# A change to a kernel

A Trainium2 kernel in raw Bass. Each change is traced through the code before it is run; then its result is given, and at the end why.

## The inputs

From the reference program:

~~~python
D_MODEL = 1024
BATCH = 1
SEQ = 256
DEPTH = 2
HEAD_DIM = 64
MLA_HEADS = D_MODEL // 2 // HEAD_DIM
MLA_NOPE = 64
MLA_ROPE = 32
MLA_QK = MLA_NOPE + MLA_ROPE
MLA_V = HEAD_DIM
Q_LORA = 3 * D_MODEL // 8
KV_LORA = D_MODEL // 4
ROPE_THETA = 10000.0
Q_BLOCK = 128
DIL_HEADS = D_MODEL // 2 // HEAD_DIM
DIL_HD = HEAD_DIM
DIL_PATTERNS = ((128, 1), (512, 4), (2048, 16))
DIL_Q_BLOCK = 64
N_BUCKETS = 32
MAX_DIST = 1024
MIX_WIDTH = MLA_HEADS * MLA_V + DIL_HEADS * DIL_HD
IN_SPLITS = (Q_LORA, KV_LORA, MLA_ROPE, DIL_HEADS * DIL_HD, DIL_HEADS * DIL_HD, DIL_HEADS * DIL_HD)
IN_WIDTH = sum(IN_SPLITS)
D_FF = 2816
CONV_W = 3
EPS = 1e-6
GRID_W = 64
CTX_LEN = 256
ATTN_W = D_MODEL // 2
N_Q_HEADS = ATTN_W // HEAD_DIM
N_KV_HEADS = max(1, N_Q_HEADS // 4)
GQA_GROUP = N_Q_HEADS // N_KV_HEADS
KV_W = N_KV_HEADS * HEAD_DIM
ROPE_AXIS_DIM = HEAD_DIM // 2
FOURIER_W = D_MODEL // 4
FOURIER_GROUPS = 4
FOURIER_GROUP_DIM = FOURIER_W // FOURIER_GROUPS
HYENA_BANDS = 16
def setup_inputs(seed=0):
    out = dict(first_inputs(seed))
    for name, value in second_inputs(seed + 1).items():
        if name != "x":
            out[name + "_2"] = value
    return out
def setup_inputs(seed=0):
    import zlib
    import numpy as np
    out = dict(_drawn_inputs(seed))
    spreads = {}
    factors = {'attn_norm': 7.655,
     'g_cq': 8.0,
     'g_ckv': 8.0,
     'g_mla_q': 8.0,
     'g_mla_k': 8.0,
     'g_dil_q': 8.0,
     'g_dil_k': 8.0,
     'conv_b': 5.238,
     'g_pre_mix_2': 3.54,
     'g_post_mix_2': 16.594,
     'g_post_ffn_2': 20.339,
     'g_q_2': 8.0,
     'g_k_2': 8.0,
     'b_hy_conv_2': 30.431,
     'hy_b1_2': 6.263,
     'hy_fr1_2': 8.0,
     'hy_b2_2': 4.174,
     'hy_fr2_2': 8.0,
     'b_ffn_conv_2': 7.129,
     'g_pre_ffn_2': 3.62}
    for name, (base, spread) in spreads.items():
        noise = np.random.default_rng([zlib.crc32(name.encode()), seed]).standard_normal(out[name].shape)
        drawn = base * np.exp(spread * noise) if base else spread * noise
        out[name] = jnp.asarray(drawn.astype(out[name].dtype))
    for name, factor in factors.items():
        out[name] = (out[name] * factor).astype(out[name].dtype)
    return out
~~~

## The kernel

This version passes the check below. Parts that the changes do not touch are left out, as marked.

~~~python
from contextlib import ExitStack
import numpy as np
import concourse.bass as bass
from concourse import mybir
F32 = mybir.dt.float32
I32 = mybir.dt.int32
FR = mybir.dt.float32r
ALU = mybir.AluOpType
ACT = mybir.ActivationFunctionType
AX_X = mybir.AxisListType.X
P = 128
SEQ, D, L = 256, 1024, 2
KD = D // P
NT = SEQ // P
HEADS, HD, MQK, ROPE = 8, 64, 96, 32
# ... lines 16 to 83 left out
    row, col = np.repeat(np.arange(4), 64), np.tile(np.arange(64), 4)
# ... lines 85 to 89 left out
def build(nc, A, out, known):
    ctx = ExitStack()
    def sb(name, shape, dt=F32):
        return ctx.enter_context(nc.sbuf_tensor(name, shape, dt))
    def sem(name):
        return ctx.enter_context(nc.semaphore(name))
    with ctx:
# ... lines 97 to 105 left out
        scr = sb("scr", [P, 9 * 512])
# ... lines 107 to 109 left out
        mx = sb("mx", [P, 16])
        den = sb("den", [P, 16])
        rden = sb("rden", [P, 16])
# ... lines 113 to 125 left out
        gq2 = sb("gq2", [P, L, 2, HD])
        cs2 = sb("cs2", [P, 2, NT, 32])
        def w_at(off, *shape):
            n = int(np.prod(shape))
            v = W[:, off:off + n]
            names = "abcde"[:len(shape)]
            return v.rearrange("p (%s) -> p %s" % (" ".join(names), " ".join(names)),
                               **{c: s for c, s in zip(names[:-1], shape[:-1])}) if len(shape) > 1 else v
# ... lines 134 to 141 left out
        stage = w_at(8192, NGRP, P)
        toep = w_at(0, HEADS, TOEP)
        rcs = w_at(3072, 2, NT, 16)
# ... lines 145 to 150 stand in the diff
        dT = w_at(14464, 8, SEQ)
        act1 = w_at(11648, NJ, SEQ)
        sqd = w_at(14464, 8, SEQ)
# ... lines 154 to 157 left out
        foud = w_at(3072, 2, P)
        KFL = [w_at(3328 + 1024 * l, 2, 2, HYW) for l in range(L)]
        gg = w_at(5376, 2, D)
# ... lines 161 to 166 stand in the diff
        sqb = w_at(T0 + 7168, 4, 10, HD)
        act2 = w_at(T0, NJ, 512)
        mixo = w_at(T0, 4, D)
        raw_h = w_at(T0 + 4096, 2, KD, P)
# ... lines 171 to 179 left out
        V_full = sem("V_full")
        V_free = sem("V_free")
        S_full = sem("S_full")
        S_free = sem("S_free")
# ... lines 184 to 188 left out
        exp_done = sem("exp_done")
# ... lines 190 to 199 left out
        ident_in = sem("ident_in")
        latent_norm = sem("latent_norm")
        mla_heads = sem("mla_heads")
# ... lines 203 to 209 stand in the diff
        rows_in = sem("rows_in")
        rows_normalised = sem("rows_normalised")
        silu_done = sem("silu_done")
# ... lines 213 to 218 left out
        vector_step = sem("vector_step")
        x_in = sem("x_in")
        SEM = {"act_split": act_split, "feat_high": feat_high, "feat_split": feat_split, "piece_high": piece_high,
               "piece_split": piece_split, "V_full": V_full, "V_free": V_free, "S_full": S_full, "S_free": S_free, "block2_in":
               block2_in, "centre_tap": centre_tap, "cond_silu": cond_silu, "dil_heads": dil_heads,
               "exp_done": exp_done, "ffn_act": ffn_act, "filter_abs": filter_abs, "filter_ready":
               filter_ready, "gain1_in": gain1_in, "gate_diag": gate_diag, "gqa_heads": gqa_heads,
# ... lines 226 to 232 stand in the diff
               "table_out": table_out, "table_spread": table_spread, "vector_step": vector_step, "x_in":
               x_in}
        FULL = {"V": V_full, "S": S_full}
        FREE = {"V": V_free, "S": S_free}
# ... lines 237 to 240 left out
        def mark(cat, *key, by=1):
            count[cat] = count.get(cat, 0) + by
            marks[(cat,) + key] = count[cat]
            if cat in ("V_free", "S_free"):
                marks[(cat,) + key] = marks[("n", cat[0]) + key] + 1
            return by
        def at(cat, *key):
            return known.get((cat,) + key, 1)
        def bank(kind, *key):
            n = known.get(("n", kind) + key, 0)
            return (PSV if kind == "V" else PSS)[:, n % 4, :]
# ... lines 252 to 256 left out
        def sc(i):
            return S2[:, (i % 2) * 512:(i % 2) * 512 + 512]
        def probs(i):
            return S2[:, 1024 + (i % 3) * 512:1536 + (i % 3) * 512]
        def pT(i):
            return S2[:, 2560 + (i % 4) * 512:3072 + (i % 4) * 512]
        def cbuf(i):
            return S2[:, (i % 8) * 512:(i % 8) * 512 + 512]
        def col(name, k, rows=P):
# ... lines 266 to 349 left out
        def slot_view(i):
            kin, n, _ = chunks[i]
# ... lines 352 to 383 left out
        diag = w_at(T0 + 9984, KD, P)
# ... lines 385 to 391 left out
        def units_block1():
            u = []
            for h in range(8):
                r = slice(64 * (h % 2), 64 * (h % 2) + 64)
# ... lines 396 to 408 stand in the diff
            for t in range(NT):
                for h in range(8):
                    g = h // 4
# ... lines 412 to 427 stand in the diff
        SQD = float(np.sqrt(D))
        FILTER_AT = {2 * (5 * l + p) + 1: (l, p) for l in range(L) for p in range(5)}
        def size(ap):
            n = 1
# ... lines 432 to 437 stand in the diff
            nth = {"V": 0, "S": 0}
            chunk_n = [0]
            piece_n = [0]
# ... lines 441 to 448 left out
            def mm(o, a, b, start=True, stop=True):
                return pe.matmul(o, a, b, start=start, stop=stop, skip_group_check=True)
# ... lines 451 to 477 left out
            def transposes(kind, key, pairs, rows=P):
                b = open_(kind, *key)
                for k, (src, cols) in enumerate(pairs):
                    ins = pe.transpose(b[0:src.shape[-1], cols], src, ident[0:rows, 0:rows])
                    if k < len(pairs) - 1:
                        settle(ins)
                ins.then_inc(FULL[kind], mark(kind + "_full", *key))
# ... lines 485 to 519 left out
            def project_split(tiles, ns, key, kinds="VS", off=0, tail=False):
                banks = [(t, kinds[t % 2], open_(kinds[t % 2], *key, t), n) for t, n in zip(tiles, ns)]
                for bank_, q, w in piece_order(banks, KD // 2, tail):
                    t, kind, b, n = bank_
                    for k in range(2):
                        c = slice(off + t * P, off + (t + 1) * P)
# ... lines 526 to 529 left out
            def tile_split(ntok, *key):
                w = piece()
                b = open_("V", *key)
                for k in range(KD):
                    ins = mm3(b[:, 0:ntok], (w[0][:, k, :], w[1][:, k, :]), (hH[:, k, 0:ntok], hL[:, k, 0:ntok]), k == 0, k == KD - 1)
                ins.then_inc(V_full, mark("V_full", *key))
# ... lines 536 to 542 stand in the diff
                        pe.wait_ge(V_free, at("V_free", ph, "qkT", 1, 2))
                        pe.wait_ge(S_free, at("S_free", ph, "qkT", 1, 3))
                    if i < n:
                        u = units[i]
                        kind = "V" if u["bias"] is not None else "S"
                        b = open_(kind, ph, "score", i)
                        for k, (q, ky, cols) in enumerate(u["scores"]):
# ... lines 550 to 570 stand in the diff
                for i in range(len(cs) + 1 if cs else 0):
                    modulation_step(l, cs, i)
            def modulation_step(l, cs, i):
# ... lines 574 to 576 left out
                if i < len(cs):
                    b = open_("V", "modrow", l, cs[i])
                    for h in range(2):
                        w = chunk()
                        for k in range(4):
                            ins = mm(b[32 * k:32 * k + 32, :], csil[:, 4 * h + k, :], w[:, k, :], h == 0, h == 1)
# ... lines 583 to 595 left out
            def hyena_filter(l, part):
                ph = ("filter", l)
                hw1, hw2, hw3 = hws[l]
                if part == 0:
                    pe.wait_ge(block2_in, at("block2_in", "all"))
                    mm(open_("V", ph, "h1")[0:64, 0:SEQ], hw1, zt).then_inc(V_full, mark("V_full", ph, "h1"))
                if part == 1:
                    pe.wait_ge(sine_done, at("sine_done", ph, 1))
                    mm(open_("V", ph, "h2")[0:64, 0:SEQ], hw2, h1[0:64, :]).then_inc(V_full, mark("V_full", ph, "h2"))
                if part == 2:
                    pe.wait_ge(sine_done, at("sine_done", ph, 2))
                    for t in range(NT):
                        mm(open_("V", ph, "h3", t), h2[0:64, t * P:(t + 1) * P], hw3).then_inc(V_full, mark("V_full", ph, "h3", t))
# ... lines 609 to 637 left out
            for l in range(L):
# ... lines 639 to 654 left out
                for base, kin, n in ((0, 3, 384), (3, 2, 512)):
                    pe.wait_ge(V_free, at("V_free", ph, "lat", base, 0))
                    pe.wait_ge(S_free, at("S_free", ph, "lat", base, 1))
# ... lines 658 to 665 left out
                if l == 0:
                    pe.wait_ge(table_spread, at("table_spread", "all"))
                    for h in range(HEADS):
                        src = bands[0][:, h, :] if h < 5 else bands[5][:, h - 5, :]
                        ins = mm(open_("VS"[h % 2], "band", h)[:, 0:TOEP], flip, src)
# ... lines 671 to 673 left out
                for t in range(NT):
                    for g in range(2):
                        transposes("VS"[g], (ph, "dT", t, g),
                                   [(dqk[:, t, 8 * g + 2 * k:8 * g + 2 * k + 2, :].rearrange("p a b -> p (a b)"),
                                     slice(k * P, k * P + P)) for k in range(4)])
                def mla_transposes(t):
                    pe.wait_ge(mla_heads, at("mla_heads", ph))
                    for g in range(4):
                        transposes("VS"[g % 2], (ph, "qkT", t, g), [(qk[:, t, 4 * g + k, :], slice(k * P, k * P + P)) for k in range(4)])
# ... lines 683 to 689 stand in the diff
                have_features(ph + ("ffn",), range(NT))
                ffn(ph, SEQ, range(NT), act1)
            for l in range(L):
# ... lines 693 to 696 left out
                def gate_rows(which):
                    for v in range(nt // 2):
                        pe.wait_ge(gate_diag, at("gate_diag", ph, which, v))
                        for h in range(2):
                            b = open_("V", ph, "gate", which, v, h)
                            for k in range(4):
                                ins = mm(b[:, k * P:(k + 1) * P], ones[:, :], diag[:, 4 * h + k, :])
# ... lines 704 to 712 left out
                for s in range(nt // 2):
# ... lines 714 to 718 left out
                    pe.wait_ge(S_free, at("S_free", ph, "fl", s, 1))
# ... lines 720 to 723 left out
                    pe.wait_ge(S_free, at("S_free", ph, "fd", s))
# ... lines 725 to 748 left out
                for t in range(4):
                    if t < nt:
                        transposes("V", (ph, "bqT", t), [(bqk[:, t, 2 * k:2 * k + 2, :].rearrange("p a b -> p (a b)"),
                                                          slice(k * P, k * P + P)) for k in range(4)])
                    transposes("S", (ph, "bkT", t), [(bqk[:, t, 8:10, :].rearrange("p a b -> p (a b)"), slice(0, P))])
# ... lines 754 to 760 stand in the diff
                to_features(ph + ("ffn",), range(nt), 1, MOD2[l]["ffn"])
                gate_rows(1)
                have_features(ph + ("ffn",), range(nt))
                ffn(ph, ntok, range(nt), act2)
                modulation(1, MOD2[l]["end"])
        def parameter_rows(eng, half):
            eng.wait_ge(ones_written, at("ones_written", "all"))
            n = 0
            for name, rows in COLS:
                dims = " ".join("abc"[:len(A[name].shape)])
                w = 64 if name in HALF else P
                src = A[name].rearrange(f"{dims} -> ({dims})").rearrange("(r n) -> r n", n=w)
                r = 0
                while r < rows:
                    g, p0 = divmod(COL[name] + r, P)
                    k = min(rows - r, P - p0)
                    for c in range(0, P, w):
                        n += 1
                        if n % 2 == half:
                            eng.dma_start(stage[p0:p0 + k, g, c:c + w], src[r:r + k, :]).then_inc(rows_in, mark("rows_in", "all", by=16))
                    r += k
        @block.sync
        def _(sp):
# ... lines 784 to 787 left out
            for i, (kin, n, parts) in enumerate(chunks):
# ... lines 789 to 795 left out
                for (ks, cs), src in parts:
                    sp.dma_start(v[:, ks, cs], src).then_inc(loaded[i % SLOTS], 16)
# ... lines 798 to 823 left out
        def _(gp):
# ... lines 825 to 871 left out
            gp.wait_ge(residual_updated, at("residual_updated", ("b2", L - 1), "ffn", 1))
            for t in range(NT):
                load(out[0, t * P:(t + 1) * P, :], xs[:, t, :], "out_stored", "all")
            gp.wait_ge(out_stored, at("out_stored", "all"))
        @block.vector
        def _(v):
            steps = [0]
            newest = [x_in, at("x_in", "all")]
            def step():
                steps[0] += 1
                mark("vector_step", steps[0])
                return 1
            def told(cat, *key):
                by = mark(cat, *key)
                newest[0], newest[1] = SEM[cat], marks[(cat,) + key]
                return by
            def wrap(x, k, r):
                v.tensor_scalar(k, x, INV2PI, MAGIC, ALU.mult, ALU.add).then_inc(vector_step, step())
                v.wait_ge(vector_step, steps[0])
                v.tensor_scalar(k, k, MAGIC, None, ALU.subtract).then_inc(vector_step, step())
                v.wait_ge(vector_step, steps[0])
                src = x
                for c in (C1, C2, C3):
                    v.scalar_tensor_tensor(r, k, -c, src, ALU.mult, ALU.add).then_inc(vector_step, step())
                    v.wait_ge(vector_step, steps[0])
                    src = r
                return v.tensor_scalar(r, r, PI_IN, -PI_IN, ALU.min, ALU.max)
            def rms(dst, sums, n, scale=None):
# ... lines 900 to 904 left out
                v.tensor_scalar(x, sums, n * EPS, None, ALU.add).then_inc(vector_step, step())
                v.wait_ge(vector_step, steps[0])
                v.tensor_scalar(t.bitcast(I32), x.bitcast(I32), 1, None, ALU.logical_shift_right).then_inc(vector_step, step())
                v.wait_ge(vector_step, steps[0])
                v.tensor_scalar(y.bitcast(I32), t.bitcast(I32), -1.0, 1597463007.0, ALU.mult, ALU.add).then_inc(vector_step, step())
                v.wait_ge(vector_step, steps[0])
                for _ in range(3):
                    v.tensor_tensor(t, y, y, ALU.mult).then_inc(vector_step, step())
                    v.wait_ge(vector_step, steps[0])
                    v.scalar_tensor_tensor(t, t, -0.5, x, ALU.mult, ALU.mult).then_inc(vector_step, step())
                    v.wait_ge(vector_step, steps[0])
                    v.scalar_tensor_tensor(y, t, 1.5, y, ALU.add, ALU.mult).then_inc(vector_step, step())
                    v.wait_ge(vector_step, steps[0])
                if scale is not None:
                    v.tensor_scalar(dst, dst, scale, None, ALU.mult).then_inc(vector_step, step())
# ... lines 920 to 929 left out
            def split_out(dst, src, cat, *key):
                k, c = dst
                v.tensor_copy(hH[:, k, c], src).then_inc(vector_step, step())
                v.wait_ge(vector_step, steps[0])
                return v.tensor_tensor(hL[:, k, c], src, hH[:, k, c].bitcast(F32), ALU.subtract).then_inc(SEM[cat], told(cat, *key))
            def to_features(ph, tiles, gain, shift=None, mod=(0, ()), before=None):
                tiles = list(tiles)
                for i in range(len(tiles) + 2):
# ... lines 938 to 949 left out
                    if 1 <= i <= len(tiles):
# ... lines 951 to 955 left out
                        for k in range(4):
                            o, src = raw_h[:, t % 2, k, :], b[:, k * P:(k + 1) * P]
                            if shift:
                                ins = v.tensor_scalar(o, src, gain(k, t), shift(k, t), ALU.mult, ALU.add)
                            else:
                                ins = v.tensor_scalar(o, src, gain(k, t), None, ALU.mult)
                        ins.then_inc(V_free, told("V_free", ph, "hT", t))
                    if i >= 2:
                        t = tiles[i - 2]
                        c = slice(t * P, (t + 1) * P)
# ... lines 966 to 969 left out
            def add_down(ph):
                def add(t):
                    if t >= NT:
                        return
                    for h in range(2):
                        v.wait_ge(FULL["VS"[t]], at("VS"[t] + "_full", ph, "down", t, h))
                        b = bank("VS"[t], ph, "down", t, h)
                        x = xs[:, t, h * 512:(h + 1) * 512]
                        v.tensor_tensor(x, x, b[:, :], ALU.add).then_inc(FREE["VS"[t]], told("VS"[t] + "_free", ph, "down", t, h))
# ... lines 979 to 1023 stand in the diff
                s = ntok // SEQ
                bv_, cv = (x.rearrange("p (s n) -> p s n", s=s) for x in (b[:, 0:ntok], c))
                if first:
                    return v.scalar_tensor_tensor(cv[:, :, 1:SEQ], bv_[:, :, 0:SEQ - 1], w0, cv[:, :, 1:SEQ], ALU.mult, ALU.add)
                return v.scalar_tensor_tensor(cv[:, :, 0:SEQ - 1], bv_[:, :, 1:SEQ], w2, cv[:, :, 0:SEQ - 1], ALU.mult, ALU.add)
# ... lines 1029 to 1031 left out
            def modulation_step(l, cs, i):
# ... lines 1033 to 1039 left out
                    v.tensor_copy(mrow[:, :], bank("V", "modrow", l, cs[i])).then_inc(V_free, told("V_free", "modrow", l, cs[i]))
                if i:
                    m = COL["b_mod_2"] + 48 * l + 4 * c
                    v.tensor_tensor(modc[:, l, :, 4 * c:4 * c + 4], bank("V", "modcol", l, c)[:, 0:8].rearrange("p (m v) -> p v m", v=2),
                                    colp[:, m:m + 4].unsqueeze(1).to_broadcast([P, 2, 4]), ALU.add).then_inc(V_free, told("V_free", "modcol", l, c))
            def hyena_filter(l, part):
                ph = ("filter", l)
                if part < 2:
# ... lines 1048 to 1050 left out
                    v.tensor_scalar(ha[0:64, :], bank("V", ph, h)[0:64, 0:SEQ], col(bn, l, 64), col(fn, l, 64),
                                    ALU.add, ALU.mult).then_inc(V_free, told("V_free", ph, h))
                    v.wait_ge(V_free, at("V_free", ph, h))
                    wrap(ha[0:64, :], hk[0:64, :], ha[0:64, :]).then_inc(sine_arg, told("sine_arg", ph, part + 1))
                if part == 2:
# ... lines 1056 to 1058 left out
                        v.tensor_tensor(hfil[:, t, :], bank("V", ph, "h3", t), decay[:, t, :], ALU.mult).then_inc(V_free, told("V_free", ph, "h3", t))
                    v.wait_ge(V_free, at("V_free", ph, "h3", 1))
                    v.tensor_tensor(hsum[:, :, :], hfil[:, :, 0:HYW], hfil[:, :, HYW:512], ALU.add).then_inc(vector_step, step())
                    v.tensor_tensor(hdif[:, :, :], hfil[:, :, 0:HYW], hfil[:, :, HYW:512], ALU.subtract).then_inc(vector_step, step())
                if part == 3:
                    v.wait_ge(V_full, at("V_full", ph, "hnorm"))
                    v.reciprocal(hrn, bank("V", ph, "hnorm")[:, 0:HYW]).then_inc(V_free, told("V_free", ph, "hnorm"))
# ... lines 1066 to 1073 left out
                        v.tensor_copy(KFL[l][:, f_, :, :], bank("V", ph, "KF", f_).rearrange("p (r c) -> p r c", r=2)).then_inc(V_free, told("V_free", ph, "KF", f_))
            def ffn_taps(ph, ntok, wname, l):
                for j in range(NJ):
# ... lines 1077 to 1079 left out
                    for g in range(2):
# ... lines 1081 to 1085 left out
                        taps(b[g], cbuf(2 * j + g)[:, 0:ntok], ntok, col(wname, l * 132 + u), None, True).then_inc(vector_step, step())
# ... lines 1087 to 1090 left out
                        taps(b[g], cbuf(2 * j + g)[:, 0:ntok], ntok, None, col(wname, l * 132 + 88 + u), False).then_inc(V_free, told("V_free", ph, "up", j, g))
            def rotate(x1, x2, tab, tmp):
# ... lines 1093 to 1095 left out
                v.tensor_tensor(tmp[3], x1, tab[3], ALU.mult).then_inc(vector_step, step())
                v.wait_ge(vector_step, steps[0])
                v.tensor_tensor(x1, tmp[0], tmp[1], ALU.subtract).then_inc(vector_step, step())
# ... lines 1099 to 1103 left out
                    v.tensor_copy(colp[:, g * P:g * P + n], bank("V", "cols", g)[:, 0:n]).then_inc(V_free, told("V_free", "cols", g))
            def table_and_angles():
                v.wait_ge(V_full, at("V_full", "table"))
                v.tensor_copy(tabrow, bank("V", "table")[0:HEADS, :]).then_inc(V_free, told("V_free", "table"))
                v.wait_ge(rope_in, at("rope_in", "all"))
                v.tensor_copy(posf[:, :], posi[:, :]).then_inc(vector_step, step())
                v.wait_ge(vector_step, steps[0])
                for t in range(NT):
                    v.tensor_scalar(sar2[:, 0, t, :], invf, posf[:, t:t + 1], None, ALU.mult).then_inc(vector_step, step())
                v.wait_ge(vector_step, steps[0])
                f = "p a b -> p (a b)"
                wrap(sar2[:, 0, :, :].rearrange(f), sar3[:, 0, :, :].rearrange(f), sarg[:, 1, :, :].rearrange(f)).then_inc(vector_step, step())
# ... lines 1116 to 1118 left out
                v.tensor_tensor(rcs[:, 0, :, :], rcs[:, 0, :, :], rcs[:, 0, :, :], ALU.mult).then_inc(vector_step, step())
                v.wait_ge(vector_step, steps[0])
                v.tensor_scalar(rcs[:, 0, :, :], rcs[:, 0, :, :], -2.0, 1.0, ALU.mult, ALU.add).then_inc(vector_step, step())
            v.wait_ge(ident_in, at("ident_in", "all"))
            v.tensor_reduce(fold[:, :], ident[:, :].rearrange("p (j v) -> p v j", j=4)[:, 0:2, :], AX_X, ALU.add).then_inc(cond_pads, mark("cond_pads", "fold"))
            v.wait_ge(x_in, at("x_in", "all"))
            for l in range(L):
# ... lines 1126 to 1134 left out
                    v.tensor_copy(o, b[:, :].rearrange("p (h d) -> p h d", h=8)).then_inc(V_free, told("V_free", ph, "in", i, 0))
                def head_scale(h_, n):
                    rms(h_, h_, n)
                    hk_ = h_.rearrange("p (t h) -> p t h", t=NT)[:, :, 8:16]
                    v.tensor_scalar(hk_, hk_, float(np.sqrt(n)), None, ALU.mult).then_inc(vector_step, step())
# ... lines 1140 to 1143 left out
                v.tensor_copy(lat[:, 0, 0:QL], b[:, 0:QL]).then_inc(V_free, told("V_free", ph, "in", 0, 0))
# ... lines 1145 to 1148 left out
                v.tensor_copy(qk[:, 0, 8:16, 64:96], b[:, KVL:KVL + ROPE].unsqueeze(1).to_broadcast([P, 8, ROPE])).then_inc(V_free, told("V_free", ph, "in", 1, 0))
                splits_to(first_piece[ph, "in", 2])
                v.wait_ge(sum_of_squares, at("sum_of_squares", ph, "lat", 3, 1))
                v.tensor_scalar(ss[:, 8:10], ss[:, 8:10], float(KVL / QL), None, ALU.mult).then_inc(vector_step, step())
# ... lines 1153 to 1168 left out
                v.tensor_reduce(hr[:, 0:32].rearrange("p (k h) -> p k h", k=8), sqd.rearrange("p k (h d) -> p k h d", h=4),
                                    AX_X, ALU.add).then_inc(vector_step, step())
# ... lines 1171 to 1176 left out
                    v.tensor_copy(qk[:, 0, 4 * c:4 * c + 4, :], b[:, 0:384].rearrange("p (h d) -> p h d", h=4)).then_inc(V_free, told("V_free", ph, "lift", 0, c, 0))
                x = dqk[:, :, :, :].rearrange("p t h d -> p (t h) d")
                v.tensor_tensor(x, x, hr[:, 0:32].unsqueeze(2).to_broadcast([P, 32, HD]), ALU.mult).then_inc(dil_heads, told("dil_heads", ph))
# ... lines 1180 to 1183 left out
                    v.tensor_copy(vh[:, 0, 4 * c:4 * c + 4, :], bh[:, :, 64:128]).then_inc(V_free, told("V_free", ph, "lift", 3, c, 0))
# ... lines 1185 to 1187 left out
                        v.tensor_copy(toep[:, h, :], bank("V", "band", h)[:, 0:TOEP]).then_inc(V_free, told("V_free", "band", h))
# ... lines 1189 to 1228 left out
                        v.tensor_tensor(x, x, b[:, :], ALU.add).then_inc(V_free, told("V_free", ph, "out", c, t))
# ... lines 1230 to 1232 left out
                    v.tensor_tensor(x, x, bank("V", ph, "out", 1, t), ALU.add).then_inc(V_free, told("V_free", ph, "out", 1, t))
# ... lines 1234 to 1237 left out
            for l in range(L):
# ... lines 1239 to 1264 left out
                            v.tensor_copy(gg[:, s, h * 512:(h + 1) * 512], b[:, :]).then_inc(V_free, told("V_free", ph, "gate", w, s, h))
# ... lines 1266 to 1271 left out
                        v.tensor_tensor(xs[:, t, :], xs[:, t, :], mixo[:, t, :], ALU.add).then_inc(residual_updated, told("residual_updated", ph, stage_, t))
# ... lines 1273 to 1290 left out
                for m in range(6):
# ... lines 1292 to 1296 left out
                    taps(b, c, ntok, col("w_hy_conv_2", 18 * l + m), None, True).then_inc(vector_step, step())
# ... lines 1298 to 1305 left out
                for t0, t1, h0, h1_ in parts:
                    n, nh = t1 - t0, h1_ - h0
                    h_ = hr[:, 0:40].rearrange("p (t h) -> p t h", t=4)[:, t0:t1, h0:h1_]
                    v.tensor_reduce(h_, sqb[:, t0:t1, h0:h1_, :], AX_X, ALU.add).then_inc(vector_step, step())
# ... lines 1310 to 1312 left out
                    v.tensor_scalar(hk_, hk_, float(np.sqrt(HD)), None, ALU.mult).then_inc(vector_step, step())
                    v.wait_ge(vector_step, steps[0])
                    x = bqk[:, t0:t1, h0:h1_, :]
                    v.tensor_tensor(x, x, h_.unsqueeze(3).to_broadcast([P, n, nh, HD]), ALU.mult).then_inc(vector_step, step())
                    v.wait_ge(vector_step, steps[0])
                    for j, hs in ((0, (0, 8)), (1, (8, 10))):
                        if hs[0] >= h0:
                            x = bqk[:, t0:t1, hs[0]:hs[1], :]
                            v.tensor_tensor(x, x, gq2[:, l, j, :].unsqueeze(1).unsqueeze(1).to_broadcast([P, n, hs[1] - hs[0], HD]), ALU.mult).then_inc(vector_step, step())
                    v.wait_ge(vector_step, steps[0])
                for t in range(NT):
# ... lines 1324 to 1329 left out
                    if t == 0:
                        ins.then_inc(vector_step, step())
# ... lines 1332 to 1336 left out
                for s in range(nt // 2):
# ... lines 1338 to 1340 left out
                    v.tensor_copy(uT.rearrange("p t c -> p (t c)"), b[:, :]).then_inc(V_free, told("V_free", ph, "uT", s))
                    for f_ in range(2):
# ... lines 1343 to 1350 left out
                        if f_ == 0:
                            ins.then_inc(vector_step, step())
# ... lines 1353 to 1362 left out
                    v.tensor_tensor(h2_, h2_, hy[:, 0:2, c], ALU.mult).then_inc(vector_step, step())
# ... lines 1364 to 1370 left out
                    v.tensor_copy(bqT[:, 0:4, t * P:(t + 1) * P], b[:, :].rearrange("p (k n) -> p k n", k=4)).then_inc(V_free, told("V_free", ph, "bqT", t))
# ... lines 1372 to 1378 left out
                            v.tensor_copy(mixo[:, t, c * 512:(c + 1) * 512], b[:, :]).then_inc(V_free, told("V_free", ph, "out", c, t))
                        if c == 1:
                            post("mix", [t])
                v.wait_ge(residual_updated, at("residual_updated", ph, "mix", nt - 1))
# ... lines 1383 to 1391 left out
                        v.tensor_copy(mixo[:, t, h * 512:(h + 1) * 512], b[:, :]).then_inc(V_free, told("V_free", ph, "down", t, h))
                    post("ffn", [t])
                v.wait_ge(residual_updated, at("residual_updated", ph, "ffn", nt - 1))
                modulation(1, MOD2[l]["end"])
        @block.scalar
        def _(ac):
# ... lines 1398 to 1417 left out
            def sumsq(x, n, c, *key):
# ... lines 1419 to 1421 left out
                ac.activation(junk[:, 0:n], x, ACT.Square, accum_out=ss[:, c:c + 1]).then_inc(sum_of_squares, mark("sum_of_squares", *key))
            def to_features(ph, tiles, gain, shift=None):
                for t in tiles:
# ... lines 1425 to 1431 left out
                    ins.then_inc(S_free, mark("S_free", ph, "hT", t))
                    ac.wait_ge(S_free, at("S_free", ph, "hT", t))
                    ac.wait_ge(V_free, at("V_free", ph, "hT", t))
                    copy(hH[:, :, t * P:(t + 1) * P], raw_h[:, t % 2, :, :]).then_inc(feat_high, mark("feat_high", ph, t))
            def attention(ph, units, heads=None):
                n = len(units)
                for i in range(n + 2):
                    if heads and i in (5, 6):
                        heads(i - 5)
                    if i < n:
# ... lines 1442 to 1456 stand in the diff
                            ins.then_inc(S_free, mark("S_free", ph, "score", i))
                    if i >= 2:
                        j = i - 2
                        if j >= 4:
                            ac.wait_ge(V_full, at("V_full", ph, "pv", (j - 4) | 1))
                        ac.wait_ge(S_full, at("S_full", ph, "pT", j))
                        b = bank("S", ph, "pT", j)
                        copy(pT(j), b[:, :]).then_inc(S_free, mark("S_free", ph, "pT", j))
            def ffn_centre(ph, ntok, wname, bname, l):
                for j in range(NJ + 1):
# ... lines 1467 to 1474 left out
                    if j < NJ:
                        for g in range(2):
# ... lines 1477 to 1482 left out
                            ac.activation(cbuf(2 * j + g)[:, 0:ntok], b[:, 0:ntok], ACT.Identity,
                                              scale=col(wname, l * 132 + 44 + u), bias=col(bname, l * 44 + u)).then_inc(centre_tap, mark("centre_tap", ph, j, g))
# ... lines 1485 to 1490 left out
            for l in range(L):
# ... lines 1492 to 1503 left out
                def input_rows(i, o):
# ... lines 1505 to 1507 left out
                    copy(o, b[:, :].rearrange("p (h d) -> p h d", h=8)).then_inc(S_free, mark("S_free", ph, "in", i, 1))
# ... lines 1509 to 1511 left out
                copy(lat[:, 1, 0:QL], b[:, 0:QL]).then_inc(S_free, mark("S_free", ph, "in", 0, 1))
# ... lines 1513 to 1516 left out
                copy(qk[:, 1, 8:16, 64:96], b[:, KVL:KVL + ROPE].unsqueeze(1).to_broadcast([P, 8, ROPE])).then_inc(S_free, mark("S_free", ph, "in", 1, 1))
# ... lines 1518 to 1522 left out
                for kin, base, nm in ((3, 0, "g_cq"), (2, 3, "g_ckv")):
# ... lines 1524 to 1527 left out
                    ins.then_inc(S_free, mark("S_free", ph, "lat", base, 1))
                input_rows(3, dqk[:, 1, 8:16, :])
                ac.wait_ge(V_free, at("V_free", ph, "in", 3, 0))
                ac.wait_ge(S_free, at("S_free", ph, "in", 3, 1))
                ac.activation(sqd, dqk[:, :, :, :].rearrange("p t h d -> p (t h d)").rearrange("p (k n) -> p k n", k=8), ACT.Square).then_inc(head_squares, mark("head_squares", ph, "dil"))
                splits_to(first_piece[ph, "in", 4], 1)
                for c in range(2):
                    ac.wait_ge(S_full, at("S_full", ph, "lift", 0, c, 1))
                    b = bank("S", ph, "lift", 0, c, 1)
                    copy(qk[:, 1, 4 * c:4 * c + 4, :], b[:, 0:384].rearrange("p (h d) -> p h d", h=4)).then_inc(S_free, mark("S_free", ph, "lift", 0, c, 1))
                for c in range(2):
# ... lines 1539 to 1541 left out
                    copy(vh[:, 1, 4 * c:4 * c + 4, :], bh[:, :, 64:128]).then_inc(S_free, mark("S_free", ph, "lift", 3, c, 1))
                if l == 0:
                    for h in range(1, HEADS, 2):
                        ac.wait_ge(S_full, at("S_full", "band", h))
                        copy(toep[:, h, :], bank("S", "band", h)[:, 0:TOEP]).then_inc(S_free, mark("S_free", "band", h))
                ac.wait_ge(V_free, at("V_free", ph, "lift", 3, 1, 0))
                ac.wait_ge(S_free, at("S_free", ph, "lift", 3, 1, 1))
                ac.activation(sq_heads, qk[:, :, :, :].rearrange("p t h d -> p (t h d)"), ACT.Square).then_inc(head_squares, mark("head_squares", ph, "mla"))
                input_rows(4, dvh[:, 1, :, :])
                for t in range(NT):
                    ac.wait_ge(S_full, at("S_full", ph, "dT", t, 1))
                    b = bank("S", ph, "dT", t, 1)
                    copy(dT[:, 4:8, t * P:(t + 1) * P], b[:, :].rearrange("p (k n) -> p k n", k=4), col("g_dil_k", l)).then_inc(S_free, mark("S_free", ph, "dT", t, 1))
                splits_to(first_piece[ph, "out", 0], 1)
                def mla_columns(t):
                    for g in (1, 3):
                        ac.wait_ge(S_full, at("S_full", ph, "qkT", t, g))
                        b = bank("S", ph, "qkT", t, g)
                        copy(qkT[0:MQK, 4 * g:4 * g + 4, t * P:(t + 1) * P], b[0:MQK, :].rearrange("p (k n) -> p k n", k=4),
                             gmc[0:MQK, l, g // 2:g // 2 + 1]).then_inc(S_free, mark("S_free", ph, "qkT", t, g))
# ... lines 1562 to 1569 left out
            for l in range(L):
# ... lines 1571 to 1575 left out
                for t in range(4):
                    if l:
                        ac.wait_ge(residual_updated, at("residual_updated", ("b2", l - 1), "ffn", t))
# ... lines 1579 to 1585 left out
                for t in range(1, nt, 2):
                    ac.wait_ge(S_full, at("S_full", ph, "q", t))
                    b = bank("S", ph, "q", t)
                    copy(bqk[:, t, 0:8, :].rearrange("p (j g) d -> p g j d", g=2),
                              b[:, :].rearrange("p (g j d) -> p g j d", g=2, d=HD)).then_inc(S_free, mark("S_free", ph, "q", t))
                splits_to(first_piece[ph, "kvf"] + 3)
                for t in range(1, 4, 2):
# ... lines 1593 to 1598 left out
                    ins.then_inc(S_free, mark("S_free", ph, "kvf", t))
                for m in range(6):
# ... lines 1601 to 1603 left out
                    ac.activation(hy[:, m, 0:ntok], b[:, 0:ntok], ACT.Identity, scale=col("w_hy_conv_2", 18 * l + 6 + m),
                                      bias=col("b_hy_conv_2", 6 * l + m)).then_inc(centre_tap, mark("centre_tap", ph, "hy", m))
                ac.wait_ge(V_free, at("V_free", ph, "kvf", 2))
                ac.wait_ge(S_free, at("S_free", ph, "kvf", 3))
# ... lines 1608 to 1652 left out
def kernel(**inputs):
# ... lines 1654 to 1659 left out
    for _ in range(2):
        nc = _bacc.Bacc("TRN2", target_bir_lowering=False, num_devices=1)
        A = {n[3:]: nc.dram_tensor(n, a.shape, mybir.dt.from_np(a.dtype), kind="ExternalInput").ap() for n, a in arrays.items()}
# ... lines 1663 to 1666 left out
~~~

## The check

Each version is built for the chip and then run in the instruction-level simulator with its race detector on. The run must end, and the outputs must be finite and agree with the reference within bounds. A version can fail by a data race, a semaphore race, a deadlock, NaN or inf, wrong values, a read of memory that it has not written, or a refusal by the build. The simulator fills memory that was never written with NaN and refuses most reads of bytes that still belong to an earlier tile.

## Change 1, to the kernel above

~~~diff
--- before.py
+++ after.py
@@ -145,6 +145,7 @@
         rtab = w_at(18432, 4, NT, 2, 16)
         qk = w_at(3200, NT, 16, MQK)
         dqk = w_at(6272, NT, 16, HD)
+        ao1 = w_at(6272, NT, 16, HD)
         vh = w_at(8320, NT, HEADS, HD)
         dvh = w_at(9344, NT, HEADS, HD)
         qkT = w_at(10368, 16, SEQ)
@@ -161,6 +162,7 @@
         T0 = 7424
         bqk = w_at(T0, 4, 10, HD)
         bv = w_at(T0 + 2560, 4, 2, HD)
+        ao2 = w_at(T0, 4, 8, HD)
         ft = w_at(T0 + 3072, 4, FOW)
         hy = w_at(T0 + 4096, 6, 512)
         bqT = w_at(T0 + 7168, 5, 512)
@@ -203,7 +205,6 @@
         modulation_ready = sem("modulation_ready")
         ones_written = sem("ones_written")
         out_stored = sem("out_stored")
-        probs_ready = sem("probs_ready")
         residual_updated = sem("residual_updated")
         rope_in = sem("rope_in")
         row_max = sem("row_max")
@@ -226,7 +227,7 @@
                "head_squares": head_squares, "hyena_out": hyena_out, "hyena_prod": hyena_prod,
                "hyena_u": hyena_u, "ident_in": ident_in, "latent_norm": latent_norm, "mla_heads":
                mla_heads, "modulation_ready": modulation_ready, "ones_written": ones_written,
-               "out_stored": out_stored, "probs_ready": probs_ready, "residual_updated":
+               "out_stored": out_stored, "residual_updated":
                residual_updated, "rope_in": rope_in, "row_max": row_max, "rows_in": rows_in,
                "rows_normalised": rows_normalised, "silu_done": silu_done, "sine_arg": sine_arg,
                "sine_done": sine_done, "sum_of_squares": sum_of_squares, "table_in": table_in,
@@ -396,13 +397,13 @@
                 u.append(dict(scores=[(dT[r, h // 2, t * P:(t + 1) * P], dT[r, 4 + h // 2, :], slice(t * SEQ, (t + 1) * SEQ))
                                       for t in range(NT)],
                               bias=[toep[:, h, P:P + SEQ], toep[:, h, 0:SEQ]], nseg=2, pair=h % 2,
-                              pv=[(dvh[:, k, h, :], t, k, k) for t in range(NT) for k in range(NT)],
-                              dst=(4 + h // 2, slice(SEQ, 512))))
+                              pv=[(dvh[:, k, h, :], t, k) for t in range(NT) for k in range(NT)],
+                              rows=(ao1, range(NT), h), dst=(4 + h // 2, SEQ)))
             for h in range(8):
                 u.append(dict(scores=[(qkT[0:MQK, h, t * P:(t + 1) * P], qkT[0:MQK, 8 + h, :], slice(t * SEQ, (t + 1) * SEQ))
                                       for t in range(NT)], bias=None, nseg=2, pair=h % 2,
-                              pv=[(vh[:, k, h, :], t, k, k) for t in range(NT) for k in range(NT)],
-                              dst=(h // 2, slice(SEQ, 512))))
+                              pv=[(vh[:, k, h, :], t, k) for t in range(NT) for k in range(NT)],
+                              rows=(ao1, range(NT), 8 + h), dst=(h // 2, SEQ)))
             return u
         def units_block2(l):
             u = []
@@ -412,16 +413,16 @@
                     r = slice(64 * g, 64 * g + 64)
                     u.append(dict(scores=[(bqT[r, h % 4, t * P:(t + 1) * P], bqT[r, 4, :], slice(0, 512))],
                                   bias=None, nseg=1, pair=h % 2,
-                                  pv=[(bv[:, k, g, :], 0, k, k) for k in range(4)],
-                                  dst=(h // 2, slice(t * P, (t + 1) * P))))
+                                  pv=[(bv[:, k, g, :], 0, k) for k in range(4)],
+                                  rows=(ao2, range(t, t + 1), h), dst=(h // 2, t * P)))
             if l == 0:
                 for h in range(8):
                     g = h // 4
                     r = slice(64 * g, 64 * g + 64)
                     u.append(dict(scores=[(bqT[r, h % 4, SEQ + t * P:SEQ + (t + 1) * P], bqT[r, 4, SEQ:512], slice(t * SEQ, (t + 1) * SEQ))
                                           for t in range(NT)], bias=None, nseg=2, pair=h % 2,
-                                  pv=[(bv[:, 2 + k, g, :], t, k, k) for t in range(NT) for k in range(NT)],
-                                  dst=(h // 2, slice(SEQ, 512))))
+                                  pv=[(bv[:, 2 + k, g, :], t, k) for t in range(NT) for k in range(NT)],
+                                  rows=(ao2, range(2, 4), h), dst=(h // 2, SEQ)))
             return u
         units1 = units_block1()
         units2 = [units_block2(l) for l in range(L)]
@@ -432,6 +433,10 @@
             for d in ap.shape[1:]:
                 n *= d
             return n
+        def out_pair(units, i):
+            n = len(units)
+            j = n - 1 if i == n + 4 else i - 6
+            return j if 0 <= j and (j < n - 1 or i == n + 4) and units[j]["pair"] == 1 else None
         block = ctx.enter_context(nc.Block())
         @block.tensor
         def _(pe):
@@ -536,7 +541,7 @@
                 owed.append(piece_used)
             def attention(ph, units, l=0, mods={}, heads=None):
                 n = len(units)
-                for i in range(n + 4):
+                for i in range(n + 5):
                     if heads and i in (5, 6):
                         heads(i - 5)
                     if heads and i == 8:
@@ -550,21 +555,30 @@
                             ins = mm(b[:, cols], q, ky)
                         ins.then_inc(FULL[kind], mark(kind + "_full", ph, "score", i))
                     if 2 <= i < n + 2:
-                        pe.wait_ge(probs_ready, at("probs_ready", ph, i - 2))
+                        if units[i - 2]["bias"] is not None:
+                            pe.wait_ge(exp_done, at("exp_done", ph, i - 2))
+                        else:
+                            pe.wait_ge(S_free, at("S_free", ph, "score", i - 2))
                         transposes("S", (ph, "pT", i - 2),
                                    [(probs(i - 2)[:, c * P:(c + 1) * P], slice(c * P, c * P + P)) for c in range(4)])
-                    if i >= 4 and units[i - 4]["pair"] == 1:
+                    if 4 <= i < n + 4 and units[i - 4]["pair"] == 1:
                         pe.wait_ge(S_free, at("S_free", ph, "pT", i - 4))
                         b = open_("V", ph, "pv", i - 4)
                         for m in (i - 5, i - 4):
                             u = units[m]
-                            r = slice(64 * u["pair"], 64 * u["pair"] + 64)
-                            two = u["nseg"] == 2
-                            nk = NT if two else 4
-                            for v, t, k, _ in u["pv"]:
-                                pcol = (2 * t + k) * P if two else k * P
-                                ins = mm(b[r, t * P:(t + 1) * P], v, pT(m)[:, pcol:pcol + P], start=(k == 0), stop=(k == nk - 1))
+                            nseg = u["nseg"]
+                            nk = NT if nseg == 2 else 4
+                            for v, t, k in u["pv"]:
+                                pcol = (nk * t + k) * P
+                                o = (nseg * u["pair"] + t) * HD
+                                ins = mm(b[:, o:o + HD], pT(m)[:, pcol:pcol + P], v, start=(k == 0), stop=(k == nk - 1))
                         ins.then_inc(V_full, mark("V_full", ph, "pv", i - 4))
+                    j = out_pair(units, i)
+                    if j is not None:
+                        pe.wait_ge(V_free, at("V_free", ph, "pv", j))
+                        rows, ts, h = units[j]["rows"]
+                        transposes("V", (ph, "outT", j), [(rows[:, t, h - 1:h + 1, :].rearrange("p h d -> p (h d)"), slice(k * P, k * P + P))
+                                                          for k, t in enumerate(ts)])
                     if i in mods:
                         modulation(l, [mods[i]])
             def modulation(l, cs):
@@ -683,7 +697,7 @@
                 pe.wait_ge(V_free, at("V_free", ph, "dT", 1, 0))
                 pe.wait_ge(S_free, at("S_free", ph, "dT", 1, 1))
                 attention(ph, units1, 0, MOD1[l]["units"], mla_transposes)
-                pe.wait_ge(V_free, at("V_free", ph, "pv", 15))
+                pe.wait_ge(V_free, at("V_free", ph, "outT", 15))
                 for c in range(2):
                     project_split(range(NT), [512] * NT, (ph, "out", c), "VV", SEQ, tail=c == 1)
                 to_features(ph + ("ffn",), range(NT), 0, MOD1[l]["ffn"])
@@ -754,7 +768,7 @@
                 pe.wait_ge(V_free, at("V_free", ph, "bqT", nt - 1))
                 pe.wait_ge(S_free, at("S_free", ph, "bkT", 3))
                 attention(ph, units2[l], 1, MOD2[l]["units"])
-                pe.wait_ge(V_free, at("V_free", ph, "pv", len(units2[l]) - 1))
+                pe.wait_ge(V_free, at("V_free", ph, "outT", len(units2[l]) - 1))
                 pe.wait_ge(hyena_out, at("hyena_out", ph, nt // 2 - 1))
                 for c in range(2):
                     project_split(range(nt), [512] * nt, (ph, "out", c), tail=c == 1)
@@ -979,45 +993,42 @@
                 return add
             def attention(ph, units, l=0, mods={}, heads=None):
                 n = len(units)
-                for i in range(n + 4):
+                for i in range(n + 5):
                     if heads and i in (5, 6):
                         heads(i - 5)
                     if i < n:
                         u = units[i]
                         g = u["nseg"]
+                        m = (2 * i) % 16
                         if u["bias"] is not None:
                             v.wait_ge(V_full, at("V_full", ph, "score", i))
                             b = bank("V", ph, "score", i)
                             for t in range(2):
-                                ins = v.tensor_tensor(sc(i)[:, t * SEQ:(t + 1) * SEQ], b[:, t * SEQ:(t + 1) * SEQ], u["bias"][t], ALU.add)
+                                ins = v.tensor_tensor_reduce(sc(i)[:, t * SEQ:(t + 1) * SEQ], b[:, t * SEQ:(t + 1) * SEQ], u["bias"][t],
+                                                             -1.0, 3.0e38, ALU.add, ALU.min, mx[:, m + t:m + t + 1])
                             ins.then_inc(V_free, told("V_free", ph, "score", i))
-                            v.wait_ge(V_free, at("V_free", ph, "score", i))
-                            src = sc(i)
                         else:
                             v.wait_ge(S_full, at("S_full", ph, "score", i))
                             src = bank("S", ph, "score", i)
-                        m = (2 * i) % 16
-                        v.tensor_reduce(mx[:, m:m + g], src.rearrange("p (g k) -> p g k", g=g), AX_X, ALU.max, negate=True).then_inc(row_max, told("row_max", ph, i))
-                    if 1 <= i < n + 1:
-                        j = i - 1
-                        g = units[j]["nseg"]
-                        w = 512 // g
-                        if units[j]["bias"] is not None:
-                            v.wait_ge(exp_done, at("exp_done", ph, j))
-                        else:
-                            v.wait_ge(S_free, at("S_free", ph, "score", j))
-                        m = (2 * j) % 16
-                        v.reciprocal(rden[:, m:m + g], den[:, m:m + g]).then_inc(vector_step, step())
+                            v.tensor_reduce(mx[:, m:m + g], src.rearrange("p (g k) -> p g k", g=g), AX_X, ALU.max, negate=True).then_inc(row_max, told("row_max", ph, i))
+                    if 4 <= i < n + 4 and units[i - 4]["pair"] == 1:
+                        u = units[i - 4]
+                        g = u["nseg"]
+                        rows, ts, h = u["rows"]
+                        m = (2 * (i - 5)) % 16
+                        d, r_ = (x[:, m:m + 4].rearrange("p (u t) -> p u t", u=2)[:, :, 0:g] for x in (den, rden))
+                        v.wait_ge(V_full, at("V_full", ph, "pv", i - 4))
+                        v.reciprocal(r_, d).then_inc(vector_step, step())
                         v.wait_ge(vector_step, steps[0])
-                        for t in range(g):
-                            ins = v.tensor_scalar(probs(j)[:, t * w:(t + 1) * w], probs(j)[:, t * w:(t + 1) * w],
-                                                  rden[:, m + t:m + t + 1], None, ALU.mult)
-                        ins.then_inc(probs_ready, told("probs_ready", ph, j))
-                    if i >= 4 and units[i - 4]["pair"] == 1:
-                        u = units[i - 4]
-                        v.wait_ge(V_full, at("V_full", ph, "pv", i - 4))
-                        b = bank("V", ph, "pv", i - 4)
-                        split_out(u["dst"], b[:, 0:SEQ if u["nseg"] == 2 else P], "V_free", ph, "pv", i - 4)
+                        v.tensor_tensor(rows[:, ts.start:ts.stop, h - 1:h + 1, :].rearrange("p t u d -> p u t d"),
+                                        bank("V", ph, "pv", i - 4)[:, 0:2 * g * HD].rearrange("p (u t d) -> p u t d", u=2, t=g),
+                                        r_.unsqueeze(3).to_broadcast([P, 2, g, HD]), ALU.mult).then_inc(V_free, told("V_free", ph, "pv", i - 4))
+                    j = out_pair(units, i)
+                    if j is not None:
+                        c, t0 = units[j]["dst"]
+                        n_ = P * units[j]["nseg"]
+                        v.wait_ge(V_full, at("V_full", ph, "outT", j))
+                        split_out((c, slice(t0, t0 + n_)), bank("V", ph, "outT", j)[:, 0:n_], "V_free", ph, "outT", j)
                     if i in mods:
                         modulation(l, [mods[i]])
             def taps(b, c, ntok, w0, w2, first):
@@ -1442,15 +1453,17 @@
                         u = units[i]
                         g = u["nseg"]
                         w = 512 // g
-                        ac.wait_ge(row_max, at("row_max", ph, i))
                         src = sc(i)
-                        if u["bias"] is None:
+                        if u["bias"] is not None:
+                            ac.wait_ge(V_free, at("V_free", ph, "score", i))
+                        else:
+                            ac.wait_ge(row_max, at("row_max", ph, i))
                             ac.wait_ge(S_full, at("S_full", ph, "score", i))
                             src = bank("S", ph, "score", i)
                         m = (2 * i) % 16
                         for t in range(g):
                             ins = ac.activation(probs(i)[:, t * w:(t + 1) * w], src[:, t * w:(t + 1) * w], ACT.Exp,
-                                                bias=mx[:, m + t:m + t + 1], accum_out=den[:, m + t:m + t + 1])
+                                                scale=1.0 if u["bias"] is None else -1.0, bias=mx[:, m + t:m + t + 1], accum_out=den[:, m + t:m + t + 1])
                         if u["bias"] is not None:
                             ins.then_inc(exp_done, mark("exp_done", ph, i))
                         else:
~~~

### Trace

1. Hunks in order.
- `ao1` at word 6272 (2·16·64 = 2048 words, to 8320), the same words as `dqk`. `ao2` at T0 = 7424 (2048 words), inside `bqk`.
- `probs_ready` leaves the semaphore list and the `SEM` dict.
- The unit dicts gain `rows`, `pv` loses an element, and `dst` becomes (chunk, start).
- `out_pair` is new.
- TensorE: the loop grows to n+5, the wait before `pT` is now `exp_done` or `S_free`, `pv` matmuls have swapped operands, and `outT` transposes are added in V banks. Waits after attention move from `pv` to `outT`.
- VectorE: a fused `tensor_tensor_reduce` for biased units, no normalisation of `probs`, a reciprocal and multiply after `pv`, and `split_out` after `outT`.
- ScalarE: biased units wait on `V_free` for the score and use scale -1.0.

2. `ao1` over `dqk`. Before attention, TensorE waits on `V_free` for `dT`,1,0 and `S_free` for `dT`,1,1, so its transposes of `dqk` have been evacuated. VectorE first writes `ao1` at i = 5, after `V_full` of pv 1, which TensorE issues later than those transposes. The range ends at 8320, where `vh` begins. No collision there.

3. `ao2` over `bqk`. TensorE waits on `V_free` of `bqT` nt-1 and `S_free` of `bkT` 3 before `attention`. It ends at T0+2048, below `bv` at T0+2560. `mixo` reuses T0 only after out-projection matmuls, which follow the last `outT` transposes in TensorE order. Closed.

4. `out_pair` with n = 16. At i = 7, j = 1; at i = 9, j = 3; at i = 19, j = 13; at i = 20 = n+4, j = 15. At i = 18, j = 12 has pair 0, giving None. Every odd j from 1 to 15 appears once. For n = 24, i = 28 gives 23. pv 15 is done at i = 19, one trip before its transpose. Complete.

5. Does `V_free` still count in bank order? TensorE opens per trip, after the `heads` banks at trips 5 and 6: score i (biased), pv i-4, outT, then modulation. VectorE frees in the same order: score, pv, outT, modulation. Since `marks[...] = n + 1`, equal order is what the counts need, and it holds. At i = 7 TensorE waits on V_free of pv 1, which VectorE gave at its i = 5, so no cycle is seen.

6. pv arithmetic. For nseg 2, `pcol = (2t+k)·128` and `o = (2·pair + t)·64`, so 256 columns of one bank. For nseg 1, `pcol = k·128` and o is 0 or 64. Each group ends (`k == nk - 1`) before the next `start`. The Trainium skill's PSUM page says a first matmul clears the bits of a bank, not the data; completed groups survive. The multiply views `(u t d)`, matching o, and `r_` takes columns 2·(i-5)+2u+t of `den`, matching the columns ScalarE wrote. The result goes to `rows[:, t, h-1:h+1]`, and the transpose puts head h-1 on partitions 0–63 and h on 64–127, as `dst` wants.

7. Fused reduce. The output is -(score + bias) with a running minimum from 3.0e38, so `mx` holds -max. ScalarE computes exp(-1·(-(s+b)) + (-max)), the intended value. One input is PSUM and one SBUF, which is allowed. `mx` columns 2i and 2i+1 are written before the `V_free` increment that ScalarE waits on. The builder's argument order for this call is not printed.

8. `den` ring of 8 units: unit 9 rewrites columns 2,3 of unit 1. Unit 9 needs `row_max` 9, which VectorE gives after its trip 5 reciprocal of units 0 and 1. Closed.

9. The removed block carried `v.wait_ge(exp_done, at("exp_done", ph, j))` with j = i-1. What else did that wait protect? `sc(i)` is `S2[:, (i % 2) * 512 ...]`, two slots. VectorE writes `sc(i)` and ScalarE reads it as `src = sc(i)` in exp i. Formerly VectorE at trip i-1 waited for exp i-2, so its write of `sc(i)` came after the slot's last reader.

10. Trip 0: VectorE writes columns 0..511 and increments V_free for score 0; ScalarE starts exp 0. Trip 1: VectorE writes columns 512..1023. Trip 2: VectorE executes only `v.wait_ge(V_full, at("V_full", ph, "score", 2))` before writing columns 0..511 again. Could that wait imply exp 0?
TensorE issues score 2 first in trip 2, and only afterwards reaches `pe.wait_ge(exp_done, at("exp_done", ph, i - 2))` for 0. In trips 0 and 1 the condition `2 <= i` is false, so TensorE has waited on no exp. The V bank for score 2 needs only an earlier `V_free`, which VectorE itself gives.
So nothing printed places exp 0 before that write.

11. Middle trip, i = 5: score 5 is issued after TensorE's trip-4 wait on exp 2; the write of `sc(5)` needs exp 3. VectorE's trip-4 body has no pv, since unit 0 has pair 0. Again one unit short. At i = 6, VectorE has just waited on pv 1 in trip 5, which follows TensorE's trip-5 wait on exp 3; the slot needs exp 4. The gap is on every biased trip from 2 to 7. The `heads` call at 5 and modulation lines are partly left out, but trip 2 comes before the first `heads`, and modulation in trip 1 precedes TensorE's first exp wait, so a wait on its TensorE products cannot supply the order.

12. `probs(i)`, three slots: exp i overwrites slot of unit i-3. ScalarE waits on V_free of score i, which follows V_full of score i, which TensorE issues after its pT i-3 transposes in trip i-1. That order survives. Unbiased units read PSUM directly and never touch `sc`.

13. Weighing. The arithmetic, the aliases and the bank counts hold. The lost `exp_done` wait on VectorE leaves a write-after-read on `sc`: the VectorE write for unit 2 against ScalarE's exp 0. The engines run unsynchronised except by semaphores, so a race detector should name this pair whatever the timing. The smaller risk is the builder refusing `tensor_tensor_reduce`. The forecast is a data race in block 1's first attention.

Verdict before the run: it fails with a data race (chance of passing: 7 in 100).

### Result

The version failed with a data race.

~~~text
RaceCondition: Single-core race (core 0)
WRITE(scr) without proper synchronization with prior op READ(scr) which is Activation instruction #85, but this WRITE is only synchronized with Activation instructions through #84.
Prior Instruction I-16134 : ACT Activation wait:S[V_free]>=23 out=[dt.float32@scr_set+1024:[[4608, 128], [1, 256]], dt.float32@den_set:[[16, 128], [1, 1]]] in=[dt.float32@scr_set:[[4608, 128], [1, 256]], dt.float32@mx_set:[[16, 128], [1, 1]], -1, 0] func=ActivationFunctionType.Exp 
Current Instruction I-12066 : DVE TENSOR_TENSOR_REDUCE_ADD_MIN wait:S[V_full]>=27 out=[dt.float32@scr_set:[[4608, 128], [1, 256]], dt.float32@mx_set+4:[[16, 128], [1, 1]]] in=[dt.float32@psv_set+1024:[[2048, 128], [1, 256]], dt.float32@W_set+896:[[18688, 128], [1, 256]], 300000000000000000000000000000000000000, -1] isa_opcode=174 verify=True op_name=TENSOR_TENSOR_REDUCE_ADD_MIN rd1_en=True subdim=0 shape=CustomDveShape.TTSS imm2=0.0 row=1 perf_max=0 stateful=False 
~~~

## Trying a fix

Step 10 found it: DVE `I-12066`, writing `scr_set` and `mx_set+4`, is unit 2's first reduce; Activation `I-16134` (#85) is exp 0 reading that slot. `V_full` ≥ 27 covers only through #84. The repair must supply the exp i-2 wait on VectorE for every biased trip from 2.

~~~diff
--- before.py
+++ after.py
@@ -1002,4 +1002,6 @@
                         m = (2 * i) % 16
                         if u["bias"] is not None:
+                            if i >= 2:
+                                v.wait_ge(exp_done, at("exp_done", ph, i - 2))
                             v.wait_ge(V_full, at("V_full", ph, "score", i))
                             b = bank("V", ph, "score", i)
~~~

Every biased unit follows only biased units, so `exp_done` i-2 exists, and its increment sits on the second Exp, after both reads of the slot. Exp i-2 needs VectorE only through trip i-2, so no cycle appears; bank counts do not move. The `mx`, `den`, `probs` and `ao1` orders seem covered by other waits. What remains is a fault hidden behind this race, or an unexpected sign or reduction rule in `tensor_tensor_reduce`. Chance of passing: 82 in 100.

The patched version passed the check.

The run confirms that the added wait removes the race, though the patched version was not run on a chip. The patch cures the fault and gives up only the overlap of VectorE's new sums with exp i-2, which two slots cannot allow. "every biased trip from 2" is wider than shown: trip 6 may already be ordered through S banks that `heads(1)` opens, which depends on the left-out body of `open_`.

## Why change 1 failed

The rule that decides the case is in the Trainium skill's architecture page: engines run in parallel and are ordered only through semaphores. In the earlier kernel VectorE's `v.wait_ge(exp_done, at("exp_done", ph, j))` in trip 1 held trip 2's write back until exp 0 was done.

A chip is exposed too: unit 2's sums could overwrite words that exp 0 still has to read. How often that would happen is not run.

The trace in hindsight. The forecast was right, and steps 9 and 10 decided it with the exact pair, units 0 and 2.

Step 11 claims too much: "The gap is on every biased trip from 2 to 7". At i = 6, TensorE first runs `heads(1)`, whose S-bank openings may wait on a ScalarE copy queued after exp 4. Whether they do depends on the left-out body of `open_`, so trip 6 is unproved.

Step 7's doubt about `tensor_tensor_reduce`, and step 13's smaller risk of a refusal, are settled for build and simulator: the patched version keeps the call unchanged and passed.

To carry over. When a change removes a computation together with its wait, list every pair of accesses that the wait also ordered, such as a slot's last reader on one engine and its next writer on another, and check that each pair that remains is still ordered by some other wait or chain of waits.
